# A change to a kernel

A Trainium2 kernel in Tile for eight cores. Each change is traced through the code before it is run; then its result is given, and at the end why.

## The inputs

From the reference program:

~~~python
D_MODEL = 1024
BATCH = 1
SEQ = 2048
DEPTH = 1
N_ATTN_HEADS = 4
ATTN_HEAD_DIM = 64
ATTN_V_DIM = 2 * ATTN_HEAD_DIM
ATTN_WIDTH = N_ATTN_HEADS * ATTN_V_DIM
LRU_WIDTH = D_MODEL - ATTN_WIDTH
LRU_BLOCKS = 8
LRU_BLOCK_DIM = LRU_WIDTH // LRU_BLOCKS
LRU_CONV_WIDTH = 4
LRU_CONV_LEFT = 2
LRU_C = 8.0
N_DIRECTIONS = 2
IN_WIDTH = 3 * ATTN_WIDTH + 2 * LRU_WIDTH
D_FF = 2816
FFN_CONV_WIDTH = 3
FFN_CONV_LEFT = (FFN_CONV_WIDTH - 1) // 2
Q_BLOCK = 128
NORM_EPS = 1e-6
kernel_name = "hymba_diffattn_rglru_convglu_encoder"
_drawn_inputs = setup_float32
def setup_float32(seed: int = 0) -> dict:
    key = jax.random.key(0)
    ks = jax.random.split(key, 24)
    f32 = jnp.float32
    def nrm(k, shape, scale):
        return jax.random.normal(k, shape, f32) * scale
    a0 = jax.random.uniform(ks[12], (DEPTH, N_DIRECTIONS, LRU_WIDTH), f32, 0.9, 0.999)
    s0 = a0 ** (1.0 / LRU_C)
    lru_lambda = jnp.log(s0) - jnp.log1p(-s0)
    return {
        "x": jax.random.normal(ks[0], (BATCH, SEQ, D_MODEL), f32),
        "attn_norm_g": 1.0 + nrm(ks[1], (DEPTH, D_MODEL), 0.02),
        "w_in": nrm(ks[2], (DEPTH, D_MODEL, IN_WIDTH), D_MODEL ** -0.5),
        "lambda_q1": nrm(ks[3], (DEPTH, ATTN_HEAD_DIM), 0.1),
        "lambda_k1": nrm(ks[4], (DEPTH, ATTN_HEAD_DIM), 0.1),
        "lambda_q2": nrm(ks[5], (DEPTH, ATTN_HEAD_DIM), 0.1),
        "lambda_k2": nrm(ks[6], (DEPTH, ATTN_HEAD_DIM), 0.1),
        "subln_g": 1.0 + nrm(ks[7], (DEPTH, ATTN_V_DIM), 0.02),
        "lru_conv_w": nrm(ks[8], (DEPTH, LRU_CONV_WIDTH, LRU_WIDTH), LRU_CONV_WIDTH ** -0.5),
        "lru_conv_b": nrm(ks[9], (DEPTH, LRU_WIDTH), 0.02),
        "lru_w_a": nrm(ks[10], (DEPTH, N_DIRECTIONS, LRU_BLOCKS, LRU_BLOCK_DIM, LRU_BLOCK_DIM), LRU_BLOCK_DIM ** -0.5),
        "lru_b_a": nrm(ks[11], (DEPTH, N_DIRECTIONS, LRU_WIDTH), 0.1),
        "lru_w_x": nrm(ks[13], (DEPTH, N_DIRECTIONS, LRU_BLOCKS, LRU_BLOCK_DIM, LRU_BLOCK_DIM), LRU_BLOCK_DIM ** -0.5),
        "lru_b_x": nrm(ks[14], (DEPTH, N_DIRECTIONS, LRU_WIDTH), 0.1),
        "lru_lambda": lru_lambda,
        "w_out": nrm(ks[15], (DEPTH, D_MODEL, D_MODEL), D_MODEL ** -0.5),
        "ffn_norm_g": 1.0 + nrm(ks[16], (DEPTH, D_MODEL), 0.02),
        "w_up": nrm(ks[17], (DEPTH, D_MODEL, 2 * D_FF), D_MODEL ** -0.5),
        "ffn_conv_w": nrm(ks[18], (DEPTH, FFN_CONV_WIDTH, 2 * D_FF), FFN_CONV_WIDTH ** -0.5),
        "ffn_conv_b": nrm(ks[19], (DEPTH, 2 * D_FF), 0.02),
        "w_down": nrm(ks[20], (DEPTH, D_FF, D_MODEL), D_FF ** -0.5),
        "final_norm_g": 1.0 + nrm(ks[21], (D_MODEL,), 0.02),
    }
def setup_float32(seed=0):
    import zlib
    import numpy as np
    out = dict(_drawn_inputs(seed))
    spreads = {}
    factors = {'lambda_q1': 3.932,
     'lambda_k1': 2.854,
     'lambda_q2': 8.0,
     'subln_g': 5.196,
     'lru_b_a': 5.804,
     'lru_b_x': 4.545,
     'ffn_norm_g': 4.282,
     'ffn_conv_b': 4.373,
     'final_norm_g': 2.746}
    for name, (base, spread) in spreads.items():
        noise = np.random.default_rng([zlib.crc32(name.encode()), seed]).standard_normal(out[name].shape)
        drawn = base * np.exp(spread * noise) if base else spread * noise
        out[name] = __import__('jax').numpy.asarray(drawn.astype(out[name].dtype))
    for name, factor in factors.items():
        out[name] = (out[name] * factor).astype(out[name].dtype)
    return out
def setup_inputs():
    return {k: jnp.asarray(v).astype(jnp.bfloat16) for k, v in setup_float32(0).items()}
~~~

## The kernel

This version passes the check below. Lines that stand in the diff are not repeated here, as marked.

~~~python
import numpy as np
import ml_dtypes
import concourse.bass as bass
import concourse.tile as tile
from concourse import mybir
BF = mybir.dt.bfloat16
F32 = mybir.dt.float32
AF = mybir.ActivationFunctionType
ALU = mybir.AluOpType
AX = mybir.AxisListType
GROUPS = [list(range(8))]
EPS = 1e-6
# ... lines 13 to 19 stand in the diff
    return {
        "lru_conv_w": (None, None, ch),
        "lru_conv_b": (None, ch),
        "lru_w_a": (None, None, ch, None, None),
        "lru_b_a": (None, None, ch),
        "lru_w_x": (None, None, ch, None, None),
        "lru_b_x": (None, None, ch),
        "lru_lambda": (None, None, ch),
    }
def _tables():
# ... lines 30 to 46 stand in the diff
def kernel(tc, ins, outs):
    nc = tc.nc
    with tc.tile_pool(name="sb", bufs=1) as sb, tc.tile_pool(
        name="ps", bufs=1, space=bass.MemoryType.PSUM
# ... lines 51 to 57 stand in the diff
        n = f"{name}_{cnt[0]}"
        return sb.tile(shape, dt, offset=off, name=n, tag=n)
    def P(shape, bank, name, dt=F32):
        cnt[0] += 1
        n = f"{name}_{cnt[0]}"
        return ps.tile(shape, dt, offset=bank * 2048, name=n, tag=n)
    cur = [0]
    def C(shape, dt, name):
        size = int(np.prod(shape[1:])) * (2 if dt == BF else 4)
        size = (size + 31) // 32 * 32
        t = T(shape, dt, cur[0], name)
        cur[0] += size
        return t
    pid = nc.partition_id()
    aug_np, corr_np, sc_np = _tables()
    aug_d = nc.inline_tensor(aug_np, name="aug_tab")
    sc_d = nc.inline_tensor(sc_np, name="sc_tab")
    ct_np = np.concatenate(
# ... lines 76 to 91 stand in the diff
    gatt32 = C([128, 8], F32, "gatt32")
    gffn = C([128, 8], BF, "gffn")
    gffn32 = C([128, 8], F32, "gffn32")
# ... lines 95 to 104 stand in the diff
    wga = C([64, 2, 64], BF, "wga")
    wgx = C([64, 2, 64], BF, "wgx")
    dg = C([64, 4, 128], BF, "dg")
    lq = C([128, 4, 64], BF, "lq")
# ... lines 109 to 228 stand in the diff
            pe.matmul(px[:], dg[:, t, :], xr[:, c * 512 + t : c * 512 + t + 512], start=t == 0, stop=t == 3)
        dve.tensor_scalar(xcb[:, cs], px[:], lpar32[:, 4:5], None, ALU.add)
        for w, i, dst in ((wga, 5, th_r), (wgx, 6, th_i)):
# ... lines 232 to 343 stand in the diff
        dve.scalar_tensor_tensor(tau[:, cs], uu[:, cs], 0.25, tau[:, cs], ALU.add, ALU.mult)
# ... lines 345 to 351 stand in the diff
    dve.tensor_tensor_scan(hh[0:64, :], aa[0:64, :], uu[0:64, :], 0.0, ALU.mult, ALU.add)
    dve.tensor_tensor_scan(
# ... lines 354 to 391 stand in the diff
                        pe.matmul(
                            s[:, jj, 0 : nr * 128], kt, qv[1][:, 0:nr, :], start=True, stop=True,
                            skip_group_check=True,
                        )
                    if nr < 4:
                        pe.matmul(
                            s[:, jj, nr * 128 : 512], kt, qv[0][:, nr:4, :], start=True, stop=not dia,
                            skip_group_check=True,
                        )
                    if dia:
                        pe.matmul(
                            s[:, jj, nr * 128 : nr * 128 + 128], ident, corr, start=False, stop=True,
                            skip_group_check=True,
                        )
                pt = T([128, 2, 512], BF, O_PT + 2 * KB * (npt[0] % 3), "pt")
                npt[0] += 1
                act.activation(pt[:], s[:], AF.Exp, scale=0.125)
                pts.append(pt)
            def pv(jp):
                for jj in range(2):
                    j = 2 * jp + jj
                    for b in range(4):
                        pe.matmul(
                            po[b // 2][:, b % 2, :], pts[jp][:, jj, b * 128 : (b + 1) * 128], V[:, j, :],
                            start=j == 0 and b % 2 == 0, stop=j == 15, skip_group_check=True,
                        )
            scores(0)
            for jp in range(1, 8):
# ... lines 420 to 561 stand in the diff
            cc.wait_inc(recv, 16, acquire=[ev[:]])
        nc.sync.dma_start(
            out=outs[0][0].rearrange("(r t p) n -> t p r n", r=8, t=2)[t], in_=ev[:]
        )
~~~

## The check

Each version is built for the chip and then run in the instruction-level simulator with its race detector on. The run must end, and the outputs must be finite and agree with the reference within bounds. A version can fail by a data race, a semaphore race, a deadlock, NaN or inf, wrong values, a read of memory that it has not written, or a refusal by the build. The simulator fills memory that was never written with NaN and refuses most reads of bytes that still belong to an earlier tile. Tile gives a tile its slot at its first write; tiles of one tag take their slots in the order in which the code first writes them, while other ready work may be reordered; a deadlock over slots is found when the kernel is built. The race detector takes semaphore waits and drains, with what follows from them, as order. Queue order serves between TensorE's matmuls and transposes, except in the row-tile case below; on another engine it does not order a compute instruction's write after an earlier compute instruction's read, whatever the distance. It also counts as data races, when nothing orders them, two engines on one PSUM bank and 32-partition quadrant, reads included; two matmuls from different row tiles of one tiling mode into one bank and quadrant; and two Pool instructions in which different Q7 cores both read or both write the same 16 partitions, the cores being counted from each operand's start partition. A wait on an engine's compute instruction covers its earlier compute instructions. Most reads of SBUF or PSUM bytes last written under another tensor's name are refused, padding included.

## Change 1, to the kernel above

~~~diff
--- before.py
+++ after.py
@@ -13,7 +13,6 @@
 D = 1024
 S = 2048
 DFF = 2816
-NT = 258
 KB = 1024
 def input_shard_spec():
     ch = ("core_a", "core_b", "hbm")
@@ -30,17 +29,18 @@
     bf = ml_dtypes.bfloat16
     t = np.arange(S)
     hi, lo = (t // 128) * 128.0, (t % 128) * 1.0
-    one = np.ones(S)
-    aug = np.zeros((8, 3, 4, S), np.float32)
+    one, zero = np.ones(S), np.zeros(S)
+    aug = np.zeros((8, 3, 5, S), np.float32)
     corr = np.zeros((8, 128, 128), np.float32)
     sc = np.zeros((8, 4), np.float32)
     j = np.arange(128)[:, None]
     i = np.arange(128)[None, :]
     for r in range(8):
         c = 8.0 * 2.0 ** (-2 * (r // 2 + 1))
-        aug[r, 0] = np.stack([-c * hi, -c * lo, one, one])
+        aug[r, 0] = np.stack([-c * hi, -c * lo, one, one, zero])
         aug[r, 1] = -aug[r, 0]
-        aug[r, 2] = np.stack([one, one, c * hi, c * lo])
+        aug[r, 1, 2:4] = -1.0
+        aug[r, 2] = np.stack([one, one, c * hi, c * lo, one])
         corr[r] = -2.0 * c * np.maximum(j - i, 0)
         sc[r] = [1.0 - r % 2, -(r % 2), 0.0 if r == 0 else 1.0, 0.0 if r == 7 else 1.0]
     return aug.astype(bf), corr.astype(bf), sc
@@ -51,7 +51,7 @@
     ) as ps:
         _body(tc, nc, ins, outs, sb, ps)
 def _body(tc, nc, ins, outs, sb, ps):
-    pe, act, dve, pool = nc.tensor, nc.scalar, nc.vector, nc.gpsimd
+    pe, act, dve, pool, sp = nc.tensor, nc.scalar, nc.vector, nc.gpsimd, nc.sync
     cnt = [0]
     def T(shape, dt, off, name):
         cnt[0] += 1
@@ -76,16 +76,10 @@
         [np.broadcast_to(np.eye(128, dtype=np.float32), (8, 128, 128)), corr_np.astype(np.float32)], 2
     ).astype(ml_dtypes.bfloat16)
     ct_d = nc.inline_tensor(np.ascontiguousarray(ct_np), name="ct_tab")
-    O_WOUT = 10 * KB
-    O_WUP = 26 * KB
-    O_A = O_WUP + 44 * KB
-    O_WDN = O_WUP + 88 * KB
-    O_R = O_WDN + 44 * KB
-    x = ins["x"]
+    halo_d = nc.dram_tensor("halo_rows", [8, 2, D], BF)
     ctab = C([128, 256], BF, "ctab")
     ident, corr = ctab[:, 0:128], ctab[:, 128:256]
     ident2t = C([128, 64], BF, "ident2t")
-    ones = C([128, 128], BF, "ones")
     eps = C([128, 2], F32, "eps")
     sct = C([128, 4], F32, "sct")
     gatt = C([128, 8], BF, "gatt")
@@ -95,10 +89,8 @@
     gsub = C([128, 1], BF, "gsub")
     gsub32 = C([128, 1], F32, "gsub32")
     gfin = C([128, D], BF, "gfin")
-    cwf = C([128, 3, 44], BF, "cwf")
-    cwf32 = C([128, 3, 44], F32, "cwf32")
-    cbf = C([128, 44], BF, "cbf")
-    cbf32 = C([128, 44], F32, "cbf32")
+    cwr = C([44, 4, 128], BF, "cwr")
+    cw32 = C([128, 4, 44], F32, "cw32")
     lpar = C([128, 8], BF, "lpar")
     lpar32 = C([128, 8], F32, "lpar32")
     kk = C([128, 6], F32, "kk")
@@ -109,120 +101,197 @@
     lp = C([128, 2, 64], F32, "lp")
     ls = C([128, 4], F32, "ls")
     fac = C([128, 1], F32, "fac")
-    ssq = C([128, 16], F32, "ssq")
-    rst = C([128, 16], F32, "rst")
-    mhalf = C([128, 16], F32, "mhalf")
+    ssq = C([128, 4], F32, "ssq")
+    mhalf = C([128, 4], F32, "mhalf")
     rs = C([128, 16], F32, "rs")
-    fss = C([128, 4], F32, "fss")
+    rso = C([128, 8], F32, "rso")
+    fss = C([128, 8], F32, "fss")
+    hcol = C([128, 8, 2], BF, "hcol")
+    O_WOUT = 9 * KB
     assert cur[0] <= O_WOUT, cur[0]
-    xst = [T([128, 2, D], BF, O_A + 4 * KB * i, "xst") for i in range(8)]
-    win = T([128, 8, 384], BF, O_A + 32 * KB, "win")
-    def load_x(i):
-        nc.sync.dma_start(
-            out=xst[i][:],
-            in_=x[0, i * 256 : (i + 1) * 256, :].rearrange("(t p) n -> p t n", p=128),
-        )
+    O_WUP = O_WOUT + 16 * KB
+    O_WDN = O_WUP + 88 * KB
+    O_R = O_WDN + 44 * KB
+    cur[0] = O_R
+    rQ = C([69, 8, 512], BF, "rQ")
+    QR = C([69, 8, 256], BF, "QR")
+    V = C([128, 16, 129], BF, "V")
+    O_PT = cur[0]
+    cur[0] += 6 * KB
+    oS = [C([128, 8, 128], BF, "oS") for _ in range(2)]
+    cS = [C([128, 8, 128], BF, "cS") for _ in range(2)]
+    yr = C([128, 4, 256], BF, "yr")
+    O_YSD = cur[0]
+    ysd = C([64, 8, 256], BF, "ysd")
+    xm = C([128, 2, D], BF, "xm")
+    O_X2 = cur[0]
+    x2 = C([128, 2, D], F32, "x2")
+    O_TMP = cur[0]
+    rX = T([64, 8, 512], BF, O_X2, "rX")
+    win = T([128, 8, 2560], BF, O_WUP, "win")
+    o = O_WUP + 44 * KB
+    hT = T([128, 8, 256], BF, o, "hT")
+    xs = T([128, 2, D], BF, o + 4 * KB, "xs")
+    junk = T([128, 2, D], BF, o + 8 * KB, "junk")
+    sV = T([128, 8, 2, 129], BF, o + 12 * KB, "sV")
+    o = O_WUP + 66 * KB
+    sX = T([64, 8, 512], BF, o, "sX")
+    sQ = T([64, 8, 512], BF, o + 8 * KB, "sQ")
+    x = ins["x"]
     w_in = ins["w_in"]
-    def wslice(col0, n):
-        return w_in[0, :, bass.ds(col0, n)].rearrange("(k p) c -> p k c", p=128)
     pool.dma_start(out=ctab[:], in_=ct_d[bass.ds(pid, 1), :, :].rearrange("o p f -> p (o f)"))
-    load_x(0)
-    act.dma_start(out=win[:, :, 256:320], in_=wslice(1536 + pid * 64, 64))
-    act.dma_start(out=win[:, :, 320:384], in_=wslice(2048 + pid * 64, 64))
+    for t in range(2):
+        sp.dma_start(out=xm[:, t, :], in_=x[0, bass.ds(pid * 256 + t * 128, 128), :])
     act.dma_start(out=gatt[:], in_=ins["attn_norm_g"][0, :].rearrange("(k p) -> p k", p=128))
-    load_x(1)
-    act.dma_start(out=win[:, :, 0:64], in_=wslice(pid * 64, 64))
-    act.dma_start(out=win[:, :, 64:128], in_=wslice(512 + pid * 64, 64))
-    act.dma_start(out=win[:, :, 128:256], in_=wslice(1024 + (pid // 2) * 128, 128))
-    for i in range(2, 8):
-        load_x(i)
-    o = O_R
-    QL = T([68, S], BF, o, "QL")
-    QR = T([68, S], BF, o + 4 * KB, "QR")
-    K = T([68, S], BF, o + 8 * KB, "K")
-    V = T([128, 16, 129], BF, o + 12 * KB, "V")
-    o += 16 * KB + 128
-    O_PT = o
-    o += 6 * KB
-    oE = T([128, 8, 128], BF, o, "oE")
-    oO = T([128, 8, 130], BF, o + 2 * KB, "oO")
-    ysd = T([64, 8, NT], BF, o + 4 * KB + 64, "ysd")
-    o += 8 * KB + 128
-    cE = T([128, 8, 128], BF, o, "cE")
-    cO = T([128, 8, 130], BF, o + 2 * KB, "cO")
-    yr = T([128, 4, NT], BF, o + 4 * KB + 64, "yr")
-    o += 6 * KB + 256
-    xTm = T([128, 8, NT], BF, o, "xTm")
-    o += 4 * KB + 64
-    x2p = T([128, 8, NT], F32, o, "x2p")
-    o += 8 * KB + 64
-    xr = T([64, S + 3], BF, O_A + 38 * KB, "xr")
-    gg = T([64, S], BF, O_WDN + 4 * KB, "gg")
-    xcb = T([128, S], BF, O_WDN + 8 * KB, "xcb")
-    th_r = T([128, S], F32, O_WDN + 12 * KB, "th_r")
-    th_i = T([128, S], BF, O_WDN + 20 * KB, "th_i")
-    sp = nc.sync
+    def load_win(c0, n):
+        sp.dma_start(
+            out=win[:, :, c0 : c0 + n], in_=w_in[0, :, c0 : c0 + n].rearrange("(k p) c -> p k c", p=128)
+        )
+    for c0 in (1536, 2048, 1792, 2304):
+        load_win(c0, 256)
+    for c0 in (0, 512, 256, 768):
+        load_win(c0, 256)
+    load_win(1024, 512)
+    for t_, i in ((rQ[64:69, :, 0:256], 0), (QR[64:69, :, :], 1), (rQ[64:69, :, 256:512], 2)):
+        pool.dma_start(
+            out=t_, in_=aug_d[bass.ds(pid, 1), i, :, :].rearrange("o r (R t) -> (o r) R t", R=8)
+        )
+    pool.dma_start(out=sct[:], in_=sc_d[bass.ds(pid, 1), :].to_broadcast([128, 4]))
     for d in range(2):
         hs = slice(64 * d, 64 * d + 64)
         sp.dma_start(out=lpar[hs, 7:8], in_=ins["lru_lambda"][:, d, :].rearrange("o c -> c o"))
-    for i, nm in enumerate(("lambda_q1", "lambda_k1", "lambda_q2", "lambda_k2")):
-        sp.dma_start(out=lq[:, i, :], in_=ins[nm][:, :].to_broadcast([128, 64]))
-    for d in range(2):
-        hs = slice(64 * d, 64 * d + 64)
         sp.dma_start(out=lpar[hs, 0:4], in_=ins["lru_conv_w"][0].rearrange("t c -> c t"))
         sp.dma_start(out=lpar[hs, 4:5], in_=ins["lru_conv_b"].rearrange("o c -> c o"))
         sp.dma_start(out=lpar[hs, 5:6], in_=ins["lru_b_a"][:, d, :].rearrange("o c -> c o"))
         sp.dma_start(out=lpar[hs, 6:7], in_=ins["lru_b_x"][:, d, :].rearrange("o c -> c o"))
+    for i, nm in enumerate(("lambda_q1", "lambda_k1", "lambda_q2", "lambda_k2")):
+        sp.dma_start(out=lq[:, i, :], in_=ins[nm][:, :].to_broadcast([128, 64]))
     sp.dma_start(out=wga[:], in_=ins["lru_w_a"][0, :, 0].rearrange("d i j -> i d j"))
     sp.dma_start(out=wgx[:], in_=ins["lru_w_x"][0, :, 0].rearrange("d i j -> i d j"))
-    for t_, i in ((QL, 0), (QR, 1), (K, 2)):
-        pool.dma_start(
-            out=t_[64:68, :], in_=aug_d[bass.ds(pid, 1), i, :, :].rearrange("o r s -> (o r) s")
-        )
-    pool.dma_start(out=sct[:], in_=sc_d[bass.ds(pid, 1), :].to_broadcast([128, 4]))
-    dve.memset(ones[:], 1.0)
+    wout = T([128, 8, D], BF, O_WOUT, "wout")
+    w_out = ins["w_out"]
+    sp.dma_start(out=wout[:, 0:4, :], in_=w_out[0, 0:512, :].rearrange("(k p) n -> p k n", p=128))
+    for r in range(8):
+        sp.dma_start(
+            out=wout[16 * r : 16 * r + 16, 4:8, :],
+            in_=w_out[0, 512 + 64 * r : 576 + 64 * r, :].rearrange("(f p) n -> p f n", p=16),
+        )
+    sp.dma_start(out=gffn[:], in_=ins["ffn_norm_g"][0, :].rearrange("(k p) -> p k", p=128))
+    sp.dma_start(out=gsub[:], in_=ins["subln_g"].rearrange("o p -> p o"))
+    for t in range(3):
+        sp.dma_start(out=cwr[:, t, :], in_=ins["ffn_conv_w"][0, t, :].rearrange("(k p) -> k p", p=128))
+    sp.dma_start(out=cwr[:, 3, :], in_=ins["ffn_conv_b"][0, :].rearrange("(k p) -> k p", p=128))
+    sp.dma_start(out=gfin[:], in_=ins["final_norm_g"].rearrange("(o n) -> o n", o=1).to_broadcast([128, D]))
     dve.memset(eps[:, 0:1], EPS)
     dve.memset(eps[:, 1:2], 1e-18)
     dve.memset(mhalf[:], -0.5)
-    dve.memset(V[:, :, 128:129], 1.0)
-    dve.memset(ysd[:, 7, 256:257], 0.0)
-    dve.memset(ysd[:, 0, 257:258], 0.0)
-    dve.memset(oO[:, 7, 128:129], 0.0)
-    dve.memset(oO[:, 0, 129:130], 0.0)
+    dve.memset(sV[:, :, :, 128:129], 1.0)
+    def rstd(ap, n, width):
+        pool.tensor_scalar(ap, ap, 1.0 / n, EPS, ALU.mult, ALU.add)
+        pool.tensor_tensor(ap, ap, mhalf[:, 0:width], ALU.pow)
+    act.activation(junk[:, 0, :], xm[:, 0, :], AF.Square, accum_out=ssq[:, 0:1])
+    dve.tensor_tensor_reduce(
+        junk[:, 1, :], xm[:, 1, :], xm[:, 1, :], 1.0, 0.0, ALU.mult, ALU.add, ssq[:, 1:2]
+    )
+    dve.tensor_copy(gatt32[:], gatt[:])
+    for t in range(2):
+        rstd(ssq[:, t : t + 1], D, 1)
+        dve.tensor_scalar(xs[:, t, :], xm[:, t, :], ssq[:, t : t + 1], None, ALU.mult)
+        tp = P([128, 8, 128], t, "tp", BF)
+        for k in range(8):
+            pe.transpose(tp[:, k, :], xs[:, t, k * 128 : (k + 1) * 128], ident)
+        dst = hT[:, :, t * 128 : (t + 1) * 128]
+        if t == 0:
+            for k in range(8):
+                act.activation(dst[:, k, :], tp[:, k, :], AF.Copy, scale=gatt32[:, k : k + 1])
+        else:
+            for k in range(8):
+                dve.tensor_scalar(dst[:, k, :], tp[:, k, :], gatt32[:, k : k + 1], None, ALU.mult)
+    nbk = [0]
+    def pbank():
+        nbk[0] += 1
+        return 2 + nbk[0] % 6
+    def proj(c0, name):
+        pg = P([128, 256], pbank(), name)
+        for k in range(8):
+            pe.matmul(pg[:], win[:, k, c0 : c0 + 128], hT[:, k, :], start=k == 0, stop=k == 7)
+        return pg
+    for m in range(4):
+        pg = proj(1536 + 128 * m, "pxr")
+        for e in range(2):
+            dve.tensor_copy(sX[:, 2 * m + e, 0:256], pg[64 * e : 64 * e + 64, :])
+        pg = proj(2048 + 128 * m, "pgr")
+        for e in range(2):
+            act.activation(sX[:, 2 * m + e, 256:512], pg[64 * e : 64 * e + 64, :], AF.Gelu_apprx_tanh)
+    with tc.collective(replica_groups=GROUPS, shared_outs=[rX[:]], sems=1) as cc:
+        (recv,) = cc.sems
+        cc.remote_dma_broadcast_einops(rX[:], sX[:], remote_sem=recv, rearrange="R p S c -> S p R c")
+        cc.wait_inc(recv, 16, acquire=[rX[:]])
+    for m in range(4):
+        pg = proj(128 * m, "pq")
+        for e in range(2):
+            dve.tensor_copy(sQ[:, 2 * m + e, 0:256], pg[64 * e : 64 * e + 64, :])
+        pg = proj(512 + 128 * m, "pk")
+        for e in range(2):
+            act.copy(sQ[:, 2 * m + e, 256:512], pg[64 * e : 64 * e + 64, :])
+    with tc.collective(replica_groups=GROUPS, shared_outs=[rQ[0:64]], sems=1) as cc:
+        (recv,) = cc.sems
+        cc.remote_dma_broadcast_einops(rQ[0:64], sQ[:], remote_sem=recv, rearrange="R p S c -> S p R c")
+        cc.wait_inc(recv, 16, acquire=[rQ[0:64]])
+    for t in range(2):
+        pv = P([128, 4, 128], pbank(), "pv")
+        for k in range(8):
+            pe.matmul(
+                pv[:], hT[:, k, t * 128 : (t + 1) * 128], win[:, k, 1024:1536], start=k == 0, stop=k == 7
+            )
+        for c in range(2):
+            (act.copy if c else dve.tensor_copy)(sV[:, c::2, t, 0:128], pv[:])
+    with tc.collective(replica_groups=GROUPS, shared_outs=[V[:]], sems=1) as cc:
+        (recv,) = cc.sems
+        Vr = V[:].rearrange("p (R t) v -> p R (t v)", R=8)
+        cc.remote_dma_broadcast_einops(
+            Vr, sV[:].rearrange("p S t v -> p S (t v)"), remote_sem=recv, rearrange="R p S c -> S p R c"
+        )
+        cc.wait_inc(recv, 16, acquire=[V[:]])
+    dve.tensor_copy(lpar32[:], lpar[:])
+    dve.tensor_scalar(lpar32[:, 5:7], lpar32[:, 5:7], 0.5, None, ALU.mult)
+    for h in range(2):
+        hs = slice(64 * h, 64 * h + 64)
+        dve.tensor_copy(ident2t[hs, :], ident[hs, hs])
+        for t in range(4):
+            dve.tensor_scalar(dg[:, t, hs], ident[0:64, 0:64], lpar32[0:64, t : t + 1], None, ALU.mult)
+    dve.tensor_copy(kk[:, 0:1], lpar[:, 7:8])
+    dve.tensor_tensor(lp[:], lq[:, 0:4:2, :], lq[:, 1:4:2, :], ALU.mult)
+    dve.tensor_reduce(ls[:, 0:2], lp[:], AX.X, ALU.add)
+    act.activation(kk[:, 1:2], kk[:, 0:1], AF.Abs)
+    act.activation(kk[:, 1:2], kk[:, 1:2], AF.Exp, scale=-1.0)
+    act.activation(kk[:, 1:2], kk[:, 1:2], AF.Ln, bias=1.0)
+    act.activation(ls[:, 2:4], ls[:, 0:2], AF.Exp)
+    dve.tensor_scalar(kk[:, 2:3], kk[:, 0:1], -1.0, 0.0, ALU.mult, ALU.max)
+    dve.tensor_tensor(kk[:, 3:4], kk[:, 1:2], kk[:, 2:3], ALU.add)
+    dve.tensor_scalar(kk[:, 4:5], kk[:, 3:4], -4.0, None, ALU.mult)
+    dve.tensor_scalar(kk[:, 5:6], kk[:, 3:4], 4.0, None, ALU.mult)
+    dve.tensor_tensor(ls[:, 0:1], ls[:, 2:3], ls[:, 3:4], ALU.subtract)
+    dve.tensor_scalar(ls[:, 1:2], ls[:, 0:1], 0.2, None, ALU.add)
+    dve.scalar_tensor_tensor(fac[:], ls[:, 1:2], sct[:, 1:2], sct[:, 0:1], ALU.mult, ALU.add)
+    kneg, kpos = kk[:, 4:5], kk[:, 5:6]
+    xr = T([64, S + 3], BF, O_WDN, "xr")
+    xcb = T([128, S], BF, O_WDN + 5 * KB, "xcb")
+    th_r = T([128, S], F32, O_WDN + 9 * KB, "th_r")
+    th_i = T([128, S], BF, O_WDN + 17 * KB, "th_i")
+    aa = T([128, S], F32, O_WDN + 21 * KB, "aa")
+    tau = T([128, S], BF, O_WDN + 29 * KB, "tau")
+    uu = T([128, S], BF, O_WDN + 33 * KB, "uu")
+    O_LT = O_WDN + 37 * KB
+    hh = T([128, S], BF, O_WDN + 9 * KB, "hh")
     dve.memset(xr[:, 0:2], 0.0)
     dve.memset(xr[:, S + 2 : S + 3], 0.0)
-    dve.tensor_copy(gatt32[:], gatt[:])
-    for cs in (slice(256, 384), slice(0, 256)):
-        for k in range(8):
-            dve.tensor_scalar(win[:, k, cs], win[:, k, cs], gatt32[:, k : k + 1], None, ALU.mult)
-    def lru_params():
-        dve.tensor_copy(lpar32[:], lpar[:])
-        dve.tensor_scalar(lpar32[:, 5:7], lpar32[:, 5:7], 0.5, None, ALU.mult)
-        for h in range(2):
-            hs = slice(64 * h, 64 * h + 64)
-            dve.tensor_copy(ident2t[hs, :], ident[hs, hs])
-            for t in range(4):
-                dve.tensor_scalar(dg[:, t, hs], ident[0:64, 0:64], lpar32[0:64, t : t + 1], None, ALU.mult)
-        dve.tensor_copy(kk[:, 0:1], lpar[:, 7:8])
-        dve.tensor_tensor(lp[:], lq[:, 0:4:2, :], lq[:, 1:4:2, :], ALU.mult)
-        dve.tensor_reduce(ls[:, 0:2], lp[:], AX.X, ALU.add)
-        act.activation(kk[:, 1:2], kk[:, 0:1], AF.Abs)
-        act.activation(kk[:, 1:2], kk[:, 1:2], AF.Exp, scale=-1.0)
-        act.activation(kk[:, 1:2], kk[:, 1:2], AF.Ln, bias=1.0)
-        act.activation(ls[:, 2:4], ls[:, 0:2], AF.Exp)
-        dve.tensor_scalar(kk[:, 2:3], kk[:, 0:1], -1.0, 0.0, ALU.mult, ALU.max)
-        dve.tensor_tensor(kk[:, 3:4], kk[:, 1:2], kk[:, 2:3], ALU.add)
-        dve.tensor_scalar(kk[:, 4:5], kk[:, 3:4], -4.0, None, ALU.mult)
-        dve.tensor_scalar(kk[:, 5:6], kk[:, 3:4], 4.0, None, ALU.mult)
-        dve.tensor_tensor(ls[:, 0:1], ls[:, 2:3], ls[:, 3:4], ALU.subtract)
-        dve.tensor_scalar(ls[:, 1:2], ls[:, 0:1], 0.2, None, ALU.add)
-        dve.scalar_tensor_tensor(fac[:], ls[:, 1:2], sct[:, 1:2], sct[:, 0:1], ALU.mult, ALU.add)
-    kneg, kpos = kk[:, 4:5], kk[:, 5:6]
+    dve.tensor_copy(xr[:, 2 : S + 2].rearrange("p (R t) -> p R t", R=8), rX[:, :, 0:256])
     nmm = [0]
     def mmbank():
         nmm[0] += 1
         return 2 + nmm[0] % 2
-    def lru_gates(c):
+    for c in range(4):
         cs = slice(c * 512, (c + 1) * 512)
         px = P([128, 512], mmbank(), "px")
         for t in range(4):
@@ -232,112 +301,6 @@
             pr = P([128, 512], mmbank(), "pr")
             pe.matmul(pr[:], w[:].rearrange("i d j -> i (d j)"), xcb[0:64, cs], start=True, stop=True)
             act.activation(dst[:, cs], pr[:], AF.Tanh, bias=lpar32[:, i : i + 1], scale=0.5)
-        gx = gg[:, cs]
-        z = T([64, 512], F32, O_WDN + 2 * KB * (c % 2), "gz")
-        pool.tensor_tensor(z[:], gx, gx, ALU.mult)
-        pool.tensor_scalar(z[:], z[:], 0.044715, 1.0, ALU.mult, ALU.add)
-        pool.tensor_tensor(z[:], z[:], gx, ALU.mult)
-        act.activation(z[:], z[:], AF.Tanh, scale=0.7978845608028654)
-        dve.scalar_tensor_tensor(gx, z[:], 1.0, gx, ALU.add, ALU.mult)
-    for c in range(4):
-        hT = T([128, 8, 512], BF, O_WDN + 24 * KB + 8 * KB * (c % 2), "hT")
-        for i in (2 * c, 2 * c + 1):
-            for t in range(2):
-                tt = 2 * i + t
-                junk = T([128, D], BF, O_WDN + 40 * KB + 2 * KB * (tt % 2), "junk")
-                if tt % 4 == 3:
-                    dve.tensor_tensor_reduce(
-                        junk[:], xst[i][:, t, :], xst[i][:, t, :], 1.0, 0.0, ALU.mult, ALU.add,
-                        ssq[:, tt : tt + 1],
-                    )
-                else:
-                    act.activation(junk[:], xst[i][:, t, :], AF.Square, accum_out=ssq[:, tt : tt + 1])
-            sl = slice(2 * i, 2 * i + 2)
-            pool.tensor_scalar(rst[:, sl], ssq[:, sl], 1.0 / D, EPS, ALU.mult, ALU.add)
-            pool.tensor_tensor(rst[:, sl], rst[:, sl], mhalf[:, sl], ALU.pow)
-            for t in range(2):
-                tt = 2 * i + t
-                dve.tensor_scalar(
-                    xst[i][:, t, :], xst[i][:, t, :], rst[:, tt : tt + 1], None, ALU.mult
-                )
-                tp = P([128, 8, 128], tt % 2, "tp", BF)
-                for k in range(8):
-                    pe.transpose(tp[:, k, :], xst[i][:, t, k * 128 : (k + 1) * 128], ident)
-                q = tt % 4
-                dst = hT[:, :, q * 128 : (q + 1) * 128]
-                if tt % 2:
-                    act.copy(dst, tp[:])
-                else:
-                    dve.tensor_copy(dst, tp[:])
-        cs = slice(c * 512, (c + 1) * 512)
-        pg = P([128, 512], mmbank(), "pg")
-        for k in range(8):
-            pe.matmul(pg[:], win[:, k, 256:384], hT[:, k, :], start=k == 0, stop=k == 7)
-        dve.tensor_copy(xr[:, 2 + c * 512 : 2 + (c + 1) * 512], pg[0:64, :])
-        act.copy(gg[:, cs], pg[64:128, :])
-        pq = P([128, 512], mmbank(), "pq")
-        for k in range(8):
-            pe.matmul(pq[:], win[:, k, 0:128], hT[:, k, :], start=k == 0, stop=k == 7)
-        act.copy(QL[0:64, cs], pq[0:64, :])
-        dve.tensor_copy(K[0:64, cs], pq[64:128, :])
-        pool.tensor_copy(QR[0:64, cs], QL[0:64, cs])
-        pv = P([128, 4, 128], mmbank(), "pv")
-        for q in range(4):
-            for k in range(8):
-                pe.matmul(
-                    pv[:, q, :], hT[:, k, q * 128 : (q + 1) * 128], win[:, k, 128:256],
-                    start=k == 0, stop=k == 7,
-                )
-        dve.tensor_copy(V[:, 4 * c : 4 * c + 4, 0:128], pv[:])
-        if c == 1:
-            lru_params()
-        if c >= 1:
-            lru_gates(c - 1)
-    lru_gates(3)
-    wout = T([128, 8, D], BF, O_WOUT, "wout")
-    w_out = ins["w_out"]
-    nc.sync.dma_start(out=wout[:, 0:4, :], in_=w_out[0, 0:512, :].rearrange("(k p) n -> p k n", p=128))
-    for r in range(8):
-        nc.sync.dma_start(
-            out=wout[16 * r : 16 * r + 16, 4:8, :],
-            in_=w_out[0, 512 + 64 * r : 576 + 64 * r, :].rearrange("(f p) n -> p f n", p=16),
-        )
-    wup = []
-    for q in range(4):
-        w = T([128, 2, 2 * DFF], BF, O_WUP + 22 * KB * q, "wup")
-        nc.sync.dma_start(
-            out=w[:], in_=ins["w_up"][0, q * 256 : (q + 1) * 256, :].rearrange("(k p) n -> p k n", p=128)
-        )
-        wup.append(w)
-    xm = T([128, 2, D], BF, O_WDN + 40 * KB, "xm")
-    nc.sync.dma_start(out=xm[:], in_=x[0, bass.ds(pid * 256, 256), :].rearrange("(t p) n -> p t n", p=128))
-    with nc.allow_non_contiguous_dma(reason="halo"):
-        pool.dma_start(
-            out=xTm[:, :, 256:257],
-            in_=x[0, bass.ds((pid * 256 + 256) % S, 1), :].rearrange("t (k p) -> p k t", p=128),
-        )
-        pool.dma_start(
-            out=xTm[:, :, 257:258],
-            in_=x[0, bass.ds((pid * 256 + S - 1) % S, 1), :].rearrange("t (k p) -> p k t", p=128),
-        )
-        pool.dma_start(out=gffn[:], in_=ins["ffn_norm_g"][0, :].rearrange("(k p) -> p k", p=128))
-        pool.dma_start(out=gsub[:], in_=ins["subln_g"].rearrange("o p -> p o"))
-        for t in range(3):
-            pool.dma_start(out=cwf[:, t, :], in_=ins["ffn_conv_w"][0, t, :].rearrange("(k p) -> p k", p=128))
-        pool.dma_start(out=cbf[:], in_=ins["ffn_conv_b"][0, :].rearrange("(k p) -> p k", p=128))
-    pool.dma_start(out=gfin[:], in_=ins["final_norm_g"].rearrange("(o n) -> o n", o=1).to_broadcast([128, D]))
-    pool.tensor_copy(gffn32[:], gffn[:])
-    pool.tensor_scalar(gsub32[:], gsub[:], 0.8, None, ALU.mult)
-    pool.tensor_copy(cwf32[:], cwf[:])
-    pool.tensor_copy(cbf32[:], cbf[:])
-    aa = T([128, S], F32, O_WDN + 24 * KB, "aa")
-    tau = T([128, S], BF, O_WDN + 32 * KB, "tau")
-    uu = T([128, S], BF, O_WDN + 36 * KB, "uu")
-    hh = T([128, S], BF, O_WDN + 12 * KB, "hh")
-    def lbank():
-        return mmbank()
-    for c in range(4):
-        cs = slice(c * 512, (c + 1) * 512)
         act.activation(aa[:, cs], th_r[:, cs], AF.Exp, bias=kneg, scale=kneg)
         act.activation(tau[:, cs], th_r[:, cs], AF.Tanh, bias=kpos, scale=kpos)
         dve.scalar_tensor_tensor(uu[:, cs], aa[:, cs], 0.25, aa[:, cs], ALU.mult, ALU.mult)
@@ -345,7 +308,7 @@
         dve.scalar_tensor_tensor(th_i[:, cs], th_i[:, cs], 1.0, xcb[:, cs], ALU.add, ALU.mult)
     for c in range(4):
         cs = slice(c * 512, (c + 1) * 512)
-        lt = T([128, 512], F32, O_WDN + 2 * KB * (c % 2), "lt")
+        lt = T([128, 512], F32, O_LT + 2 * KB * (c % 2), "lt")
         act.activation(lt[:], tau[:, cs], AF.Ln, bias=eps[:, 1:2])
         act.activation(tau[:, cs], lt[:], AF.Exp, scale=0.5)
         dve.tensor_tensor(uu[:, cs], tau[:, cs], th_i[:, cs], ALU.mult)
@@ -354,38 +317,43 @@
         hh[64:128, ::-1], aa[64:128, ::-1], uu[64:128, ::-1], 0.0, ALU.mult, ALU.add
     )
     for c in range(4):
-        py = P([64, 512], lbank(), "py")
+        py = P([64, 2, 256], mmbank(), "py")
         pe.matmul(py[:], ident2t[:], hh[:, c * 512 : (c + 1) * 512], start=True, stop=True)
-        dve.scalar_tensor_tensor(
-            ysd[:, 2 * c : 2 * c + 2, 0:256],
-            py[:].rearrange("p (r t) -> p r t", r=2), 0.5,
-            gg[:, c * 512 : (c + 1) * 512].rearrange("p (r t) -> p r t", r=2),
-            ALU.mult, ALU.mult,
-        )
-    pool.tensor_copy(ysd[:, 0:7, 256:257], ysd[:, 1:8, 0:1])
-    pool.tensor_copy(ysd[:, 1:8, 257:258], ysd[:, 0:7, 255:256])
+        dve.tensor_tensor(
+            ysd[:, 2 * c : 2 * c + 2, :], py[:], rX[:, 2 * c : 2 * c + 2, 256:512], ALU.mult
+        )
     with tc.collective(replica_groups=GROUPS, shared_outs=[yr[:]], sems=1) as cc:
         (recv,) = cc.sems
-        n = cc.remote_dma_broadcast_einops(
+        cc.remote_dma_broadcast_einops(
             yr[:], ysd[:], remote_sem=recv, rearrange="R (f p) S c -> S (R p) f c", sizes=dict(f=4)
         )
         cc.wait_inc(recv, 16, acquire=[yr[:]])
+    wup = []
+    for q in range(4):
+        w = T([128, 2, 2 * DFF], BF, O_WUP + 22 * KB * q, "wup")
+        for k in range(2):
+            r0 = (2 * q + k) * 128
+            sp.dma_start(out=w[:, k, :], in_=ins["w_up"][0, r0 : r0 + 128, :])
+        wup.append(w)
+    wdn = [T([128, 11, D], BF, O_WDN + 22 * KB * q, "wdn") for q in range(2)]
+    def load_wdn(q):
+        sp.dma_start(
+            out=wdn[q][:], in_=ins["w_down"][0, q * 1408 : (q + 1) * 1408, :].rearrange("(k p) n -> p k n", p=128)
+        )
+    dve.tensor_copy(QR[0:64, :, :], rQ[0:64, :, 0:256])
     npt = [0]
     def attn(par):
-        ob = (oE, oO)[par]
         for hf in range(2):
             blocks = [par + 2 * (4 * hf + b) for b in range(4)]
-            qv = [
-                q[:].rearrange("p (r two t) -> p r two t", two=2, t=128)[:, 4 * hf : 4 * hf + 4, par, :]
-                for q in (QL, QR)
-            ]
+            ts = slice(par * 128, par * 128 + 128)
+            qv = [rQ[:, 4 * hf : 4 * hf + 4, ts], QR[:, 4 * hf : 4 * hf + 4, ts]]
             po = [P([128, 2, 129], 6 + b, "po") for b in range(2)]
             pts = []
             def scores(jp):
                 s = P([128, 2, 512], 4 * (1 - jp % 2), "s")
                 for jj in range(2):
                     j = 2 * jp + jj
-                    kt = K[:, j * 128 : (j + 1) * 128]
+                    kt = rQ[:, jp, 256 + jj * 128 : 384 + jj * 128]
                     nr = sum(1 for b in blocks if b < j)
                     dia = j in blocks
                     if nr:
@@ -420,142 +388,147 @@
                 scores(jp)
                 pv(jp - 1)
             pv(7)
+            g0 = (par * 2 + hf) * 4
+            for b in range(2):
+                dve.reciprocal(rs[:, g0 + 2 * b : g0 + 2 * b + 2], po[b][:, :, 128:129])
+            dve.tensor_scalar(rs[:, g0 : g0 + 4], rs[:, g0 : g0 + 4], fac[:, 0:1], None, ALU.mult)
             for b in range(4):
-                g = (par * 2 + hf) * 4 + b
-                dve.reciprocal(rs[:, g : g + 1], po[b // 2][:, b % 2, 128:129])
-            gs = slice((par * 2 + hf) * 4, (par * 2 + hf) * 4 + 4)
-            dve.tensor_scalar(rs[:, gs], rs[:, gs], fac[:, 0:1], None, ALU.mult)
-            on = T([128, 4, 128], BF, o, "onrm")
-            for b in range(4):
-                g = (par * 2 + hf) * 4 + b
                 dve.tensor_scalar(
-                    on[:, b, :], po[b // 2][:, b % 2, 0:128], rs[:, g : g + 1], None, ALU.mult
+                    oS[par][:, 4 * hf + b, :], po[b // 2][:, b % 2, 0:128], rs[:, g0 + b : g0 + b + 1], None, ALU.mult
                 )
-            pt2 = P([128, 4, 128], lbank(), "pt2", BF)
-            for b in range(4):
-                pe.transpose(pt2[:, b, :], on[:, b, :], ident)
-            dve.tensor_copy(ob[:, 4 * hf : 4 * hf + 4, 0:128], pt2[:])
+        with tc.collective(replica_groups=GROUPS, shared_outs=[cS[par][:]], sems=1) as cc:
+            (recv,) = cc.sems
+            cc.remote_dma_broadcast_einops(
+                cS[par][:], oS[par][:], remote_sem=recv, rearrange="R p S c -> S p R c"
+            )
+            cc.wait_inc(recv, 16, acquire=[cS[par][:]])
+    hf1 = T([128, 8, 128], BF, O_TMP, "hf1")
+    hf2 = T([128, 8, 134], BF, O_YSD, "hf2")
+    hsr = []
+    def mix(t):
+        ob = O_WDN + 22 * KB + 7 * KB * t
+        od = T([128, 4, 128], BF, ob, "od")
+        osq = T([128, 4, 128], BF, ob + KB, "osq")
+        onT = T([128, 4, 128], BF, ob + 2 * KB, "onT")
+        hs = T([128, D], BF, ob + 3 * KB, "hs")
+        xq = T([128, D], BF, ob + 5 * KB, "xq")
+        dve.tensor_tensor(od[:], cS[t][:, 0:8:2, :], cS[t][:, 1:8:2, :], ALU.add)
+        ro = rso[:, 4 * t : 4 * t + 4]
+        for h in range(4):
+            dve.tensor_tensor_reduce(
+                osq[:, h, :], od[:, h, :], od[:, h, :], 1.0, 0.0, ALU.mult, ALU.add, ro[:, h : h + 1]
+            )
+        rstd(ro, 128, 4)
+        for h in range(4):
+            dve.tensor_scalar(od[:, h, :], od[:, h, :], ro[:, h : h + 1], None, ALU.mult)
+        tq = P([128, 4, 128], 2, "tq", BF)
+        for h in range(4):
+            pe.transpose(tq[:, h, :], od[:, h, :], ident)
+        dve.tensor_scalar(onT[:], tq[:], gsub32[:, 0:1], None, ALU.mult)
+        px2 = P([128, 2, 512], 2, "px2")
+        ts = slice(t * 128, (t + 1) * 128)
+        for h in range(2):
+            for f in range(8):
+                lhs = yr[:, f, ts] if f < 4 else onT[:, f - 4, :]
+                pe.matmul(
+                    px2[:, h, :], lhs, wout[:, (f + 4) % 8, h * 512 : (h + 1) * 512], start=f == 0, stop=f == 7
+                )
+        for h in range(2):
+            hsl = slice(h * 512, (h + 1) * 512)
+            dve.tensor_tensor(x2[:, t, hsl], px2[:, h, :], xm[:, t, hsl], ALU.add)
+        ss = fss[:, t : t + 1]
+        dve.tensor_tensor_reduce(xq[:], x2[:, t, :], x2[:, t, :], 1.0, 0.0, ALU.mult, ALU.add, ss)
+        rstd(ss, D, 1)
+        dve.tensor_scalar(hs[:], x2[:, t, :], ss, None, ALU.mult)
+        hsr.append(hs)
+        tp = P([128, 8, 128], 2, "tpn", BF)
+        for k in range(8):
+            pe.transpose(tp[:, k, :], hs[:, k * 128 : (k + 1) * 128], ident)
+        for k in range(8):
+            g = gffn32[:, k : k + 1]
+            if t == 0:
+                dve.tensor_scalar(hf1[:, k, :], tp[:, k, :], g, None, ALU.mult)
+            else:
+                dve.tensor_scalar(hf2[:, k, 5:133], tp[:, k, :], g, None, ALU.mult)
     attn(0)
-    with tc.collective(replica_groups=GROUPS, shared_outs=[cE[:]], sems=1) as cc:
-        (recv,) = cc.sems
-        cc.remote_dma_broadcast_einops(cE[:], oE[:], remote_sem=recv, rearrange="R p S c -> S p R c")
-        cc.wait_inc(recv, 16, acquire=[cE[:]])
+    pc = P([128, 4, 44], 2, "pc", BF)
+    for i in range(4):
+        pe.transpose(pc[:, i, :], cwr[:, i, :], ident[0:44, 0:44])
+    dve.tensor_copy(cw32[:], pc[:])
+    dve.tensor_copy(gffn32[:], gffn[:])
+    dve.tensor_scalar(gsub32[:], gsub[:], 0.8, None, ALU.mult)
+    mix(0)
+    load_wdn(0)
     attn(1)
-    pool.tensor_copy(oO[:, 0:7, 128:129], oE[:, 1:8, 0:1])
-    pool.tensor_copy(oO[:, 1:8, 129:130], oO[:, 0:7, 127:128])
-    with tc.collective(replica_groups=GROUPS, shared_outs=[cO[:]], sems=1) as cc:
-        (recv,) = cc.sems
-        cc.remote_dma_broadcast_einops(cO[:], oO[:], remote_sem=recv, rearrange="R p S c -> S p R c")
-        cc.wait_inc(recv, 16, acquire=[cO[:]])
-    wdn = T([128, 22, D], BF, O_WDN, "wdn")
-    for q in range(2):
-        nc.sync.dma_start(
-            out=wdn[:, 11 * q : 11 * q + 11, :],
-            in_=ins["w_down"][0, q * 1408 : (q + 1) * 1408, :].rearrange("(k p) n -> p k n", p=128),
-        )
-    for t in range(2):
-        tp = P([128, 8, 128], lbank(), "tpm", BF)
-        for k in range(8):
-            pe.transpose(tp[:, k, :], xm[:, t, k * 128 : (k + 1) * 128], ident)
-        dve.tensor_copy(xTm[:, :, t * 128 : (t + 1) * 128], tp[:])
-    for d in range(8):
-        pw = P([128, NT], lbank(), "pw")
-        for f in range(4):
-            pe.matmul(pw[:], wout[:, 4 + f, d * 128 : (d + 1) * 128], yr[:, f, :], start=f == 0, stop=f == 3)
-        dve.tensor_tensor(x2p[:, d, :], pw[:], xTm[:, d, :], ALU.add)
-    oc = O_R
-    od = T([128, 4, NT], BF, oc, "od")
-    osq = T([128, 4, NT], BF, oc + 2 * KB + 64, "osq")
-    orr = T([128, 4, NT], F32, oc + 4 * KB + 128, "orr")
-    onn = T([128, 4, NT], BF, oc + 8 * KB + 256, "onn")
-    x2 = T([128, 8, NT], BF, oc + 12 * KB, "x2")
-    nb = [0]
-    def bank():
-        nb[0] += 1
-        return nb[0] % 8
-    for piece, n0, n in ((cE, 0, 128), (cO, 128, 130)):
-        cs = slice(n0, n0 + n)
-        dve.tensor_tensor(od[:, :, cs], piece[:, 0:8:2, :], piece[:, 1:8:2, :], ALU.add)
-        act.activation(osq[:, :, cs], od[:, :, cs], AF.Square)
-        for hh2 in range(2):
-            pss = P([128, 2, n], bank(), "pss")
-            pe.matmul(pss[:], ones[:], osq[:, 2 * hh2 : 2 * hh2 + 2, cs], start=True, stop=True)
-            act.activation(
-                orr[:, 2 * hh2 : 2 * hh2 + 2, cs], pss[:], AF.Ln, bias=eps[:, 0:1], scale=1.0 / 128
+    gt1 = T([128, 22, 128], BF, O_R, "gt1")
+    gt2 = T([128, 22, 132], BF, O_R + 6 * KB, "gt2")
+    nfb = [0]
+    def up(hsrc, n, gt, g0):
+        m = n - 2
+        for f in range(22):
+            nfb[0] += 1
+            i = nfb[0]
+            pu = P([128, 2, n], (0, 1, 4, 5)[i % 4], "pu")
+            ac = T([128, 2, 132], F32, O_PT + 1056 * (i % 4), "ac")
+            gl = T([128, 132], BF, O_PT + 4224 + 264 * (i % 4), "gl")
+            for half in range(2):
+                fi = f + 22 * half
+                for k in range(8):
+                    pe.matmul(
+                        pu[:, half, :], wup[k // 2][:, k % 2, fi * 128 : (fi + 1) * 128], hsrc[:, k, :],
+                        start=k == 0, stop=k == 7,
+                    )
+                a = ac[:, half, 0:m]
+                act.activation(
+                    a, pu[:, half, 1 : m + 1], AF.Identity, bias=cw32[:, 3, fi : fi + 1], scale=cw32[:, 1, fi : fi + 1]
+                )
+                dve.scalar_tensor_tensor(a, pu[:, half, 0:m], cw32[:, 0, fi : fi + 1], a, ALU.mult, ALU.add)
+                dve.scalar_tensor_tensor(a, pu[:, half, 2:n], cw32[:, 2, fi : fi + 1], a, ALU.mult, ALU.add)
+            act.activation(gl[:, 0:m], ac[:, 0, 0:m], AF.Gelu_apprx_tanh)
+            dve.tensor_tensor(gt[:, f, g0 : g0 + m], gl[:, 0:m], ac[:, 1, 0:m], ALU.mult)
+    up(hf1, 128, gt1, 1)
+    mix(1)
+    with tc.collective(replica_groups=GROUPS, shared_outs=[halo_d[:, :, :]], sems=2) as cc:
+        for i, src in enumerate((hsr[0][0:1, :], hsr[1][127:128, :])):
+            cc.remote_dma_broadcast_einops(
+                halo_d[:, i, :], src, remote_sem=cc.sems[i], repeat="R p c -> S (R p) c"
             )
-        act.activation(orr[:, :, cs], orr[:, :, cs], AF.Exp, scale=-0.5)
-        dve.scalar_tensor_tensor(onn[:, :, cs], od[:, :, cs], gsub32[:, 0:1], orr[:, :, cs], ALU.mult, ALU.mult)
-        for d in range(8):
-            pw = P([128, n], bank(), "pw2")
-            for f in range(4):
-                pe.matmul(
-                    pw[:], wout[:, f, d * 128 : (d + 1) * 128], onn[:, f, cs], start=f == 0, stop=f == 3
-                )
-            dve.tensor_tensor(x2[:, d, cs], pw[:], x2p[:, d, cs], ALU.add)
-    x2q = T([128, 8, NT], BF, oc + 24 * KB, "x2q")
-    act.activation(x2q[:], x2[:], AF.Square)
-    pn = P([128, NT], bank(), "pn")
-    for d in range(8):
-        pe.matmul(pn[:], ones[:], x2q[:, d, :], start=d == 0, stop=d == 7)
-    rn = T([128, NT], F32, oc + 17 * KB, "rn")
-    act.activation(rn[:], pn[:], AF.Ln, bias=eps[:, 0:1], scale=1.0 / D)
-    act.activation(rn[:], rn[:], AF.Exp, scale=-0.5)
-    hf_ = T([128, 8, NT], BF, oc + 19 * KB, "hf")
-    for d in range(8):
+            cc.wait_inc(cc.sems[i], 16, acquire=[halo_d[:, i, :]])
+    with nc.allow_non_contiguous_dma(reason="halo"):
+        sp.dma_start(
+            out=hcol[:, :, 0], in_=halo_d[bass.ds((pid + 7) % 8, 1), 1, :].rearrange("o (k p) -> p (o k)", p=128)
+        )
+        sp.dma_start(
+            out=hcol[:, :, 1], in_=halo_d[bass.ds((pid + 1) % 8, 1), 0, :].rearrange("o (k p) -> p (o k)", p=128)
+        )
+    for i, col in ((0, 0), (1, 133)):
         dve.scalar_tensor_tensor(
-            hf_[:, d, 1:258], x2[:, d, 0:257], gffn32[:, d : d + 1], rn[:, 0:257], ALU.mult, ALU.mult
-        )
-        dve.scalar_tensor_tensor(
-            hf_[:, d, 0:1], x2[:, d, 257:258], gffn32[:, d : d + 1], rn[:, 257:258], ALU.mult, ALU.mult
-        )
-    dve.tensor_scalar(hf_[:, :, 0:1], hf_[:, :, 0:1], sct[:, 2:3], None, ALU.mult)
-    dve.tensor_scalar(hf_[:, :, 257:258], hf_[:, :, 257:258], sct[:, 3:4], None, ALU.mult)
-    gt = T([128, 22, 256], BF, oc + 24 * KB, "gt")
-    nfb = [0]
-    O_ACC = oc + 36 * KB
-    for f in range(22):
-        res = []
-        for half in range(2):
-            fi = f + 22 * half
-            nfb[0] += 1
-            pu = P([128, NT], nfb[0] % 4, "pu")
-            for k in range(8):
-                pe.matmul(
-                    pu[:], wup[k // 2][:, k % 2, fi * 128 : (fi + 1) * 128], hf_[:, k, :], start=k == 0, stop=k == 7
-                )
-            ac = T([128, 256], F32, O_ACC + KB * (nfb[0] % 6), "ac")
-            act.activation(
-                ac[:], pu[:, 1:257], AF.Identity, bias=cbf32[:, fi : fi + 1], scale=cwf32[:, 1, fi : fi + 1]
-            )
-            dve.scalar_tensor_tensor(ac[:], pu[:, 0:256], cwf32[:, 0, fi : fi + 1], ac[:], ALU.mult, ALU.add)
-            dve.scalar_tensor_tensor(ac[:], pu[:, 2:258], cwf32[:, 2, fi : fi + 1], ac[:], ALU.mult, ALU.add)
-            res.append(ac)
-        act.activation(res[0][:], res[0][:], AF.Gelu_apprx_tanh)
-        dve.tensor_tensor(gt[:, f, :], res[0][:], res[1][:], ALU.mult)
-    for t in range(2):
-        ts = slice(t * 128, (t + 1) * 128)
-        pd = P([128, 2, 512], 4 + 2 * t, "pd")
+            hf2[:, :, col], hcol[:, :, i], sct[:, 2 + i : 3 + i], gffn32[:], ALU.mult, ALU.mult
+        )
+    dve.tensor_copy(hf2[:, :, 1:3], hf1[:, :, 0:2])
+    dve.tensor_copy(hf2[:, :, 3:5], hf1[:, :, 126:128])
+    load_wdn(1)
+    up(hf2, 134, gt2, 0)
+    pool.tensor_copy(gt1[:, :, 0:128:127], gt2[:, :, 0:4:3])
+    for t in (1, 0):
+        gsrc = gt2[:, :, 4:132] if t else gt1
+        pd = P([128, 2, 512], 6 if t else 2, "pd")
+        xo = T([128, D], F32, O_WUP + 4 * KB * t, "xo")
+        jk = T([128, D], BF, O_WUP + 8 * KB + 2 * KB * t, "jk")
+        fin = T([128, D], BF, O_WUP + 12 * KB + 2 * KB * t, "fin")
+        ev = T([128, 8, D], BF, O_WUP + 20 * KB + 16 * KB * t, "ev")
+        fs = fss[:, 2 + 3 * t : 5 + 3 * t]
         for h in range(2):
-            for dd in range(4):
-                d = 4 * h + dd
-                pe.matmul(
-                    pd[:, h, dd * 128 : (dd + 1) * 128], x2[:, d, ts], ident, start=dd == 0, stop=False,
-                    skip_group_check=True,
-                )
+            hsl = slice(h * 512, (h + 1) * 512)
             for f in range(22):
                 pe.matmul(
-                    pd[:, h, :], gt[:, f, ts], wdn[:, f, h * 512 : (h + 1) * 512], start=False, stop=f == 21,
-                    skip_group_check=True,
+                    pd[:, h, :], gsrc[:, f, :], wdn[f // 11][:, f % 11, hsl], start=f == 0, stop=f == 21
                 )
-        jk = T([128, D], BF, O_WUP + 4 * KB * t, "jk")
-        fin = T([128, D], BF, O_WUP + 8 * KB + 4 * KB * t, "fin")
-        ev = T([128, 8, D], BF, O_WUP + 20 * KB + 16 * KB * t, "ev")
-        act.activation(jk[:], pd[:].rearrange("p a b -> p (a b)"), AF.Square, accum_out=fss[:, t : t + 1])
-        pool.tensor_scalar(fss[:, t : t + 1], fss[:, t : t + 1], 1.0 / D, EPS, ALU.mult, ALU.add)
-        pool.tensor_tensor(fss[:, t : t + 1], fss[:, t : t + 1], mhalf[:, 0:1], ALU.pow)
-        dve.scalar_tensor_tensor(
-            fin[:], pd[:].rearrange("p a b -> p (a b)"), fss[:, t : t + 1], gfin[:], ALU.mult, ALU.mult
-        )
+            dve.tensor_tensor(xo[:, hsl], pd[:, h, :], x2[:, t, hsl], ALU.add)
+            act.activation(jk[:, hsl], xo[:, hsl], AF.Square, accum_out=fs[:, h : h + 1])
+        dve.tensor_tensor(fs[:, 2:3], fs[:, 0:1], fs[:, 1:2], ALU.add)
+        rstd(fs[:, 2:3], D, 1)
+        dve.scalar_tensor_tensor(fin[:], xo[:], fs[:, 2:3], gfin[:], ALU.mult, ALU.mult)
         with tc.collective(replica_groups=GROUPS, shared_outs=[ev[:]], sems=1) as cc:
             (recv,) = cc.sems
             cc.remote_dma_broadcast_einops(ev[:], fin[:], remote_sem=recv, repeat="R p f -> S p R f")
~~~

### Trace

1. The hunks, in order.
- Constants and `_tables`: `NT` goes; `aug` gains a fifth row.
- Constant area: `ones`, `cwf`, `cbf` and `rst` go; `cwr`, `cw32`, `rso`, `hcol` and DRAM `halo_d` arrive.
- Layout: `O_WOUT = 9 * KB`, with new `rQ`, `oS`, `cS`, `rX`, `sX`, `sQ`, `sV`.
- Projection: each core projects its own 256 tokens for all heads, then three collectives exchange X, QK and V.
- LRU: buffers move inside `O_WDN`; the gelu moves to the sender.
- Weight loads: `wup` after the LRU exchange, `wdn` in two tiles.
- Attention: operands come from `rQ`/`QR`, and `oS` holds rows rather than transposes.
- New `mix(t)`, row layout, banks 2 and 3.
- FFN: `up` runs on 128 and then 134 columns, in banks 0, 1, 4, 5.
- Halo collective with two semaphores, then the tail with `x2` added on VectorE.

2. Space. The listed constants come to about 7616 bytes against 9216, and the assert checks it. `O_WUP` is 25 KiB, `O_WDN` 113 KiB, `O_R` 157 KiB = 160768. From there: 8192 (`rQ`) + 4096 (`QR`) + 4128 (`V`) + 6144 + 4096 (`oS`) + 4096 (`cS`) + 2048 (`yr`) + 4096 (`ysd`) + 4096 (`xm`) + 8192 (`x2`) = 49184, so `O_TMP` = 209952. `hf1` takes 2048 and ends at 212000. The Trainium skill's SBUF page gives about 208 KiB = 212992 usable. It fits by less than 1 KiB.

3. Overlays at `O_WUP`. `win` takes 40 of 44 KiB. `sV` ends at 44 + 12 KiB + 4128 bytes, below 66 KiB. `sQ` ends at 82 of 88 KiB. `wup` is written later in code than the sends that read these, so its first writes follow their releases. In `O_WDN`, `xr` takes 4102 of 5120 bytes, and `lt` ends at 41 of 44 KiB. `hh` shares `th_r`, whose last printed reads precede the scans.

4. Do the exchanged columns reach the right core? For m = 0, e = 1, `win` column 1536 + 64 goes to `sX[:, 1]`, which is core 1's slice, as `1536 + pid * 64` was. For m = 3, e = 1 it is 1984 at slot 7. V: `sV[:, c::2, t, 0:128]` puts head h at slots 2h and 2h+1, that is `pid // 2`. The ones column is set by `dve.memset(sV[:, :, :, 128:129], 1.0)` before the send. Received `V` index j = 2R + t matches `V[:, j, :]`.

5. Augmented rows. Left rows are [-c·hi, -c·lo, 1, 1, 0], keys [1, 1, c·hi, c·lo, 1]. The fifth product is 0 and the first four are as before. `rQ[64:69]` and `QR[64:69]` are filled by DMA, `rQ[0:64]` by the collective and `QR[0:64]` by a copy, so all 69 partitions are written. Block b of half hf is R = 4hf + b, columns `par * 128`, which equals `par + 2 * (4 * hf + b)`. The key `rQ[:, jp, 256 + jj * 128 : ...]` is j = 2jp + jj. These close.

6. Gelu factor. Before: `0.5 * py * gg`, gg = (1 + tanh)·g. Now `Gelu_apprx_tanh` carries the half and `py` is multiplied once. Equal. The matmul output `py[64, 2, 256]` with a 512-wide flat operand: the kept `s[:, jj, 0 : nr * 128]` against `qv[1][:, 0:nr, :]` shows differing ranks of equal count in the opposite direction.

7. PSUM. In `proj` and `pv`, a group fills one bank. `sV` is evacuated from `pv` by VectorE and ScalarE; the two read one bank, but both read the same tile, where Tile serialises same-bank pairs of engines. In `up`, `pu[128, 2, 134]` is 1072 bytes. Half 1's `start` clears bits, not data, by the skill's PSUM page, and half 0 is already complete. ScalarE and VectorE reads of half 0 share the bank with half 1's matmuls, again within one tile, so they are ordered.

8. `mix`. `tq` is transposed per head, so dimensions lie on partitions and `gsub32` applies per partition. `yr[:, f]` pairs with `wout[:, 4 + f]`, and `onT[:, f - 4]` with `wout[:, f - 4]`, by `(f + 4) % 8`. The od sum pairs cores 2h and 2h+1. Buffers occupy `O_WDN` + 22 to 29 KiB for t = 0 and 29 to 36 KiB for t = 1. `load_wdn(0)` ends at 22 KiB, so `hs` of t = 0 survives. `load_wdn(1)` covers both but is written after the halo sends read `hsr`. `x2` takes `rX`'s bytes after `ysd` has consumed them.

9. The split convolution. `up(hf1, 128, gt1, 1)` writes tokens 1 to 126. `hf2` holds the left halo, tokens 0 and 1, 126 and 127, 128 to 255, and the right halo: 1 + 2 + 2 + 128 + 1 = 134. Output 0 is centred on token 0 with the left halo and token 1; output 3 on token 127 with 126 and 128; outputs 1 and 2 are unused; 4 to 131 are tokens 128 to 255. `gt1[:, :, 0:128:127]` takes outputs 0 and 3. Every slot of `gt1` is written. `gt1` needs 5632 of 6144 bytes, and `gt2` ends at 6144 + 5808 = 11952 of the 12288 that `rQ` and `QR` leave.

10. Halo. `halo_d[R, 0]` is core R's first row, `halo_d[R, 1]` its last. The left column reads row (pid + 7) % 8, index 1; the right reads (pid + 1) % 8, index 0. `sct` zeroes the ends with finite data. Does anything order the reads? Each broadcast has its own semaphore and `wait_inc(..., acquire=[halo_d[:, i, :]])` names the DRAM bytes before the loads of `hcol`. Whether the helper accepts a DRAM destination is not visible in the code; nothing printed contradicts it.

11. `ac` and `gl` share `O_PT`. `ac` has stride 1056, four of them to 4224; `gl` has stride 264 to 5280 of 6144. 264 is not a multiple of 32, so rounding to 32 would make adjacent `gl` tiles overlap by 24 bytes of padding. The real bytes are disjoint, and each `gl` is read by the next VectorE product only. An overlap in padding would cost a wait for release, not a cycle, since the earlier tile's reader does not depend on the later tile. Element alignment holds at 264. Whether the builder wants 32-byte offsets is not shown.

12. Operand shapes. `dve.reciprocal(rs[:, g0 + 2 * b : g0 + 2 * b + 2], po[b][:, :, 128:129])` pairs [128, 2] with [128, 2, 1]: equal counts, different rank. No hardware rule forbids it, as the access patterns have the same elements; a strict shape check would be a refusal, and none is printed. `AF.Copy` with a per-partition scale is a legal scale operand by the skill's ScalarE page. The new `rstd` keeps POOL on SBUF columns only.

13. Tail. `pd` uses banks 6 and 7 for t = 1, and 2 and 3 for t = 0. `xo`, `jk`, `fin` and `ev` lie in `wup` bytes after `up(hf2)`; `ev` ends at 52 KiB. `fs` columns are 2 to 4 and 5 to 7 of eight. `x2` in F32 is added once per half.

14. Weighing. No certain fault was found. The riskiest new access is the read of `halo_d`, closed by `acquire=[halo_d[:, i, :]]`. What remains are builder checks: the rank difference in the reciprocal, the 264-byte stride and the DRAM broadcast. The forecast is a pass, with refusal as the main alternative.

Verdict before the run: it passes the check (chance of passing: 66 in 100).

### Result

The version was refused by the build.

~~~text
AssertionError: offset=181672 for "gl_191" in pool "sb" must be at least 0 and a multiple of 32, the tile's alignment
~~~

## Trying a fix

Step 11 left this open: `O_PT` is 177184, and for `gl_191` the index is 1, so 177184 + 4224 + 264 = 181672, which is 8 past a multiple of 32. The stride needs 288; the other printed offsets are multiples of 32.

~~~diff
--- before.py
+++ after.py
@@ -471,5 +471,5 @@
             pu = P([128, 2, n], (0, 1, 4, 5)[i % 4], "pu")
             ac = T([128, 2, 132], F32, O_PT + 1056 * (i % 4), "ac")
-            gl = T([128, 132], BF, O_PT + 4224 + 264 * (i % 4), "gl")
+            gl = T([128, 132], BF, O_PT + 4224 + 288 * (i % 4), "gl")
             for half in range(2):
                 fi = f + 22 * half
~~~

With stride 288 all four `gl` slots start on a multiple of 32, each holds the 264 bytes, and the last ends at 5376 of the 6144 bytes after `O_PT`. No space is added elsewhere. The build stopped at the first `gl`, so the DRAM destination of the halo broadcast, `mix(1)` and the tail are still untested; the halo collective is the main remaining risk. A pass is somewhat more likely than not. Chance of passing: 70 in 100.

The patched version passed the check.

The run confirms that stride 288 removes the refusal, and that the space and the later parts named in the forecast hold in the check; the patched version was not run on a chip. The patch cures the fault for the check. It gives up no overlap and no part of the change, only 96 bytes of a reserve that stays inside its 6144. No other printed offset needs mending.

## Why change 1 failed

A tile placed by an explicit `offset` in pool "sb" has to start at a non-negative multiple of 32, the tile's own alignment. The rule comes from the builder's assertion, not from the element size of the data. Before the change no `gl` existed, and `ac` stepped by `KB * (nfb[0] % 6)`, so whole KiB kept it aligned. The new `gl` stride was the bare data size of [128, 132] in BF.

On a chip. The build refuses this version, so no program exists and nothing reaches a chip.

The trace in hindsight. Step 11 went wrong. It noted that "264 is not a multiple of 32", treated this as an overlap of padding that would cost only a wait, and passed on with "Element alignment holds at 264. Whether the builder wants 32-byte offsets is not shown." Element alignment is the operand rule for an access; it says nothing of where a tile may be placed.

The printed code pointed at the placement rule: `C` rounds every size with `size = (size + 31) // 32 * 32`, and the removed layout stepped by `16 * KB + 128`, `4 * KB + 64` and `6 * KB + 256`, all multiples of 32. Against that pattern, 264 was the odd one out and deserved more than a place among leftover checks in step 14.

The other builder doubts, in step 12 (the [128, 2] against [128, 2, 1] reciprocal) and step 10 (the DRAM broadcast), stand unchanged in the patched version, which passed, so the check refuses neither. The byte sums of steps 2, 9 and 11 recount correctly. Step 7 has a small slip without effect: a `proj` group does not fill a bank, since `pg` is [128, 256] in F32, 1024 of the bank's 2048 bytes; only `pv` fills one.

To carry over. When a change places tiles at hand-computed offsets with a rotating stride, check base and stride modulo the tile's alignment (32 here) for each tile, since the builder refuses an SBUF offset that is not a multiple of it even where the data bytes are disjoint and element-aligned.
